# Transformer layer with three attention branches, gates and a sixteen-expert mixture

A Trainium2 kernel in Tile, and a series of changes to it. Each change is traced through the code, then its result is given.

The kernel streams 74 weight units from HBM on the SP queue, splits each into a high and a low float32r part on ScalarE and VectorE, and multiplies with three TensorE products per block into PSUM. Python generators emit the inputs of the memory, grouped-query and neighbourhood attention, the gates and the projections, while `run` interleaves attention steps and small router jobs at their yields. SBUF tiles live in pools with one slot for most tags, so many tensors follow each other in one slot, and six gate units are computed as three "couples" through shared sums and differences. `tc.manual_schedule()` leaves the instruction order to the code; the framework adds the semaphores and hands a slot on when the last access to the earlier tile is done. Router, expert gather, expert products and the final normalisation follow.

## The inputs

The reference program's inputs, by name, type and shape:

~~~text
x: float32 [1, 512, 1024]
mem: float32 [1, 256, 1024]
w_in: float32 [1, 1024, 5888]
b_gate: float32 [1, 3072]
na_rpb: float32 [1, 8, 15, 31]
gqa_q_gain: float32 [1, 64]
gqa_k_gain: float32 [1, 64]
w_mem_kv: float32 [1, 1024, 1024]
w_branch: float32 [1, 3, 512, 1024]
w_out: float32 [1, 1024, 1024]
ln1_g: float32 [1, 1024]
ln1_b: float32 [1, 1024]
w_router: float32 [1, 1024, 16]
w_gate_up: float32 [1, 16, 1024, 2048]
w_down: float32 [1, 16, 1024, 1024]
ln2_g: float32 [1, 1024]
ln2_b: float32 [1, 1024]
~~~

## The kernel

This version passes the check below. Parts that the changes do not touch are left out, as marked.

~~~python
import math
from contextlib import ExitStack
import concourse.bass as bass
import concourse.tile as tile
from concourse import mybir
from concourse.masks import make_identity
from concourse._compat import with_exitstack
F32 = mybir.dt.float32
F32R = mybir.dt.float32r
F16 = mybir.dt.float16
I32 = mybir.dt.int32
AF = mybir.ActivationFunctionType
ALU = mybir.AluOpType
AX = mybir.AxisListType
PSUM = bass.MemoryType.PSUM
P = 128
D = 1024
S = 512
KD = 8
NT = 4
NEXP = 16
CAP = 64
DN_ALPHA = 2.0 ** 0.25
LN_EPS = 1e-5
RMS_EPS = 1e-6
NEG = -1e30
RSQRT_SEED = float(0x5F3759DF)
N_UNITS = 74
RING = ("P", "PT", "B1", "E0", "A4", "A2", "A3", "A0", "B0", "A1", "A5", "A6", "A8", "VS", "raw", "G0a", "G0b", "G1a", "lo", "X",
        "A7", "G1b", "N", "bf")
ONCE = ("G1a", "G1b", "lo")
LEAVE = {"N": 10, "bf": 10}
LAST_ROWS = "bf"
OWN_ROWS = "N"
PAIRED = {"X": ("hi3", "lo2"), "N": ("hm", "hiB")}
STAY = ("Ma", "Mb", "hi", "t", "tmp", "oh", "lo", "G1a", "G1b")
QUADS = (("A3", "A0", "B0", "A1"), ("A5", "A6", "A8", "VS"), ("raw", "G0a", "G0b", "X"), ("P", "PT", "B1", "E0"))
PAIRS = tuple(q[i:i + 2] for q in QUADS for i in (0, 2)) + (("A4", "A2"),)
QUADS += PAIRS[-1:]
PLACES = QUADS[0] + QUADS[1] + QUADS[2] + ("A7", "N", "bf") + QUADS[3] + QUADS[4]
N_SINGLE = 51
N_PAIR = N_SINGLE + len(RING) - len(ONCE)
WIDTHS = ((0, 1), (N_SINGLE, 2), (N_PAIR, 4), (112, 2), (182, 1))
N_EARLY = 12
HOMES = {30: "E0", 31: "A5", 32: "A6", 33: "bf", N_UNITS - 1: "A7"}
COUPLES = range(56, 62, 2)
X_SCALE = 1024.0
A_SCALE = 16384.0
# ... lines 49 to 83 left out
def layer_kernel(ctx: ExitStack, tc: tile.TileContext, xt, xn, first0, wu, bgate, rpb, gains, wrt,
# ... lines 85 to 87 left out
    def dump(name, ap):
        if name in dbg:
            nc.sync.dma_start(dbg[name], ap)
    cp = ctx.enter_context(tc.tile_pool(name="cp", bufs=1))
    sp = ctx.enter_context(tc.tile_pool(name="sp", bufs=4, side="right"))
    rp = ctx.enter_context(tc.tile_pool(name="rp", bufs=1))
    mixers = ExitStack()
    mp = mixers.enter_context(tc.tile_pool(name="mp", bufs=1, reuse_waits="tile"))
    ps = ctx.enter_context(tc.tile_pool(name="ps", bufs=1, space=PSUM))
    ctx.enter_context(tc.manual_schedule())
    def R(tag, shape, name, dt=F32, bufs=None):
        return (rp if tag in STAY else mp).tile(shape, dt, name=name, tag=tag, bufs=bufs)
# ... lines 100 to 102 left out
    PS_BUFS = {"mm": 3, "S0": 1, "S1": 1, "T0": 1, "T1": 1, "Y": 1}
    class Halves:
        def __init__(self, a, b):
            self.t = (a, b)
# ... lines 107 to 114 left out
    def RH(tag, name, dt=F32R):
        return Halves(*(R(tag + c, [P, 4, S], name + c, dt) for c in "ab"))
    turn = {"S": 0, "T": 0}
    def PB(tag, name, shape=(P, 512), ix=None):
# ... lines 119 to 123 left out
        return ps.tile(list(shape), F32, name=name, tag=tag, bufs=PS_BUFS[tag])
    def small(shape, name, dt=F32, bufs=2):
        return sp.tile(shape, dt, name=name, tag=name, bufs=bufs)
    def hi_lo(hi, lo, src):
        nc.scalar.copy(hi, src)
        nc.vector.tensor_tensor(lo, src, hi.bitcast(F32), op=ALU.subtract)
    def rsqrt(y, v, hv, a):
        nc.vector.tensor_scalar(y.bitcast(I32), v.bitcast(I32), -0.5, RSQRT_SEED, op0=ALU.mult, op1=ALU.add)
# ... lines 132 to 136 left out
    def rsqrt_pool(y, v):
        nc.gpsimd.tensor_tensor(y, v, minus_half[:, :y.shape[-1]], op=ALU.pow)
    twins = {}
    def twin(tag, dt=F32):
        if tag not in twins:
            twins[tag] = [R(tag, [P, 2, 1024], f"{tag}_twin", dt), 0]
        t = twins[tag]
        t[1] += 1
        return t[0][:, (t[1] - 1) % 2]
    def hi_tile(i):
        return R(("hi", "hiB", "hi3")[i % 3], [P, 1024], f"whi{i}", F32R)
    class Stream:
        AHEAD_DMA = 2
        def __init__(self):
            self.nd = 0
            self.ns = 0
            self.used = 0
            self.raw = {}
            self.hl = {}
            self.stop = self.limit = COUPLES[0]
        def _dma(self):
            i = self.nd
            if 2 <= i < 10:
                if i % 2 == 0:
                    self.wide = R(("A7", "A8", "B0", "B1")[i // 2 - 1], [P, 2, 1024], f"raw{i}")
                t = self.wide[:, i % 2]
            elif i - i % 2 in COUPLES[::2]:
                if i % 2 == 0:
                    self.wide = R("B1", [P, 2, 1024], f"raw{i}")
                t = self.wide[:, i % 2]
            else:
                t = twin("raw")
            nc.sync.dma_start(t, wu[i])
            self.raw[i] = t
            self.nd += 1
            for f in after.pop(i, ()):
                f()
        def _split(self):
            i = self.ns
            if i >= self.nd:
                self._dma()
            raw = self.raw.pop(i)
            if i in HOMES:
                both = R(HOMES[i], [P, 2, 1024], f"whl{i}", F32R)
                hi, lo = both[:, 0], both[:, 1]
            else:
                hi = hi_tile(i)
                lo = lo_tile(i)
            hi_lo(hi, lo, raw)
            self.hl[i] = (hi, lo)
            self.ns += 1
        def prefetch(self, n=2):
            while self.ns < min(self.stop, self.used + n):
                self._split()
            self.ahead()
        def ahead(self):
            while self.nd < min(self.limit, self.ns + self.AHEAD_DMA):
                self._dma()
        def take(self, n=1):
            while self.ns < self.used + n:
                self._split()
            r = [self.hl.pop(self.used + j) for j in range(n)]
            self.used += n
            return r
    def lo_tile(i):
        if i % 3 == 2:
            return R("lo2", [P, 1024], f"wlo{i}", F32R)
        return twin("lo", F32R)
    after = {}
    ws = Stream()
    fr = [R(t, [P, 2, 768], f"first{j}") for j, t in enumerate(("A2", "Ma"))]
    fh = [R(t, [P, 2, 768], f"firsth{j}", F32R) for j, t in enumerate(("A3", "E0"))]
    fl = [R(t, [P, 2, 768], f"firstl{j}", F32R) for j, t in enumerate(("A4", "Mb"))]
    def first_part(t, k, o, n):
        return t[k // 4][:, (k % 4) // 2, o + (k % 2) * n:o + (k % 2) * n + n]
    class Mem:
        def __init__(self, t):
            self.t = t
        def __getitem__(self, ix):
            r = first_part(self.t, ix[1], 0, 256)
            return r[:, ix[2]] if len(ix) > 2 else r
    memh, meml = Mem(fh), Mem(fl)
    xh = RH("G0", "xh")
    xl = RH("G1", "xl")
    xr = [R("A0", [P, 4, S], "xr0"), R("A1", [P, 4, S], "xr1")]
    def load_x(c):
        nc.sync.dma_start(xr[c // 2][:, 2 * (c % 2):2 * (c % 2) + 2], xt[:, 2 * c:2 * c + 2])
    for i in range(4):
        nc.sync.dma_start(fr[i // 2][:, i % 2], first0[:, i])
    ws.nd = 1
    for _ in range(5):
        ws._dma()
# ... lines 229 to 233 left out
    ws.hl[0] = None
    ws.ns = 1
    def split_x(c):
        hi_lo(xh[:, 2 * c:2 * c + 2], xl[:, 2 * c:2 * c + 2], xr[c // 2][:, 2 * (c % 2):2 * (c % 2) + 2])
    ident = cp.tile([P, P], F32, name="ident")
    make_identity(nc, ident)
# ... lines 240 to 247 left out
    nc.sync.dma_start(gain_t, bass.AP(tensor=gains.tensor, offset=gains.offset, ap=[[0, P], [64, 2], [1, 64]]))
    nc.gpsimd.tensor_scalar(gain_t[:, 0], gain_t[:, 0], 0.125, None, op0=ALU.mult)
    mask_t = consts[:, 384:480].rearrange("p (a d) -> p a d", a=3)
    nc.sync.dma_start(mask_t, nmask)
    bg_t = consts[:, 480:504]
    nc.sync.dma_start(bg_t, bgate)
    nc.gpsimd.tensor_scalar(bg_t, bg_t, 0.5, None, op0=ALU.mult)
    table = cp.tile([P, CAP + 48], F32, name="iota_t")
    iota_t, minus_half = table[:, :CAP], table[:, CAP:CAP + NT]
    nc.gpsimd.memset(minus_half, -0.5)
    nc.sync.dma_start(iota_t, iota)
    lnT = cp.tile([P, 5, KD], F32, name="lnT")
    nc.sync.dma_start(lnT[:, :2], lnt)
    gT = cp.tile([P, KD], F32, name="gT")
# ... lines 262 to 268 left out
    def t_unit(acc, u, rh, rl):
        h = u[0].rearrange("p (k c) -> p k c", k=KD)
        lo = u[1].rearrange("p (k c) -> p k c", k=KD)
        t_piece(acc, lambda k: h[:, k], lambda k: lo[:, k], rh, rl, KD)
# ... lines 273 to 292 left out
    ST = {}
# ... lines 294 to 337 left out
    bg = []
    def then(*fs):
        return lambda: [f() for f in fs]
    def rope_stages(q, zs, nh, which):
        n = NT * nh
        z = zs.rearrange("p m (h f) -> p (m h) f", f=64)
# ... lines 344 to 349 left out
        def s1():
            nc.scalar.activation(sq, z, AF.Square)
        def s2():
            nc.vector.tensor_reduce(ss, sq, axis=AX.X, op=ALU.add)
            nc.vector.tensor_scalar(ss, ss, 1.0 / 64.0, RMS_EPS, op0=ALU.mult, op1=ALU.add)
            rsqrt(rs, ss, sh, sa)
        def s3():
            nc.vector.tensor_tensor(z, z, rs[:, :, None].to_broadcast([P, n, 64]), op=ALU.mult)
            nc.vector.tensor_tensor(z, z, gain_t[:, which, None, :].to_broadcast([P, n, 64]), op=ALU.mult)
# ... lines 359 to 388 left out
        def sq_(pair):
            hp = 2 * (q - 1) + pair
            tp = heads_T(pair)
            for h in range(2):
# ... lines 393 to 396 left out
                nc.scalar.copy(d[hb:hb + 64], src)
                nc.vector.tensor_tensor(d[lb:lb + 64], src, d[hb:hb + 64].bitcast(F32), op=ALU.subtract)
        khh, klo = ST["khh"], ST["klo"]
        if which:
            return [s1, s2, s3, then(s4a, s4b), lambda: sk(0), lambda: sk(1)]
        return [s1, s2, s3, s4a, s4b, lambda: sq_(0), lambda: sq_(1)]
    def g_gqa():
        kk = R("A7", [P, 4, S], "kk", F32R)
        b1t = R("B1", [P, 2, 1024], "vgt")
        vg = b1t[:, 0, :512].rearrange("p (m f) -> p m f", m=NT)
        ST.update(khh=kk[:, 0:2], klo=kk[:, 2:4], vg=vg, qs=(R("A4", [P, 4, S], "qs0", F32R), R("A8", [P, 4, S], "qs1", F32R)),
                  rope=(R("VS", [P, 1024], "ropesq"), b1t[:, 1]), zr=R("B0", [P, 2, 1024], "ropeout"))
        for q in range(3):
            us = ws.take(2)
            zs = ST["A5" if q % 2 else "A6"][:, 1, :512 if q == 0 else 1024].rearrange("p (m c) -> p m c", m=NT)
            for m in range(NT):
                acc = PB("mm", f"gq{q}{m}")
                n_chunk(acc[:, :256], us, xh, xl, m)
                ws.prefetch(2 if m == NT - 1 else 1)
                yield
                if q == 0:
                    nc.scalar.copy(zs[:, m], acc[:, :P])
# ... lines 419 to 422 left out
    def g_na_v():
        v = R("B0", [P, NT, S], "v_na")
        ST["v_na"] = v
        us = ws.take(4)
        for m in range(NT):
            acc = PB("mm", f"nv{m}")
            c = slice(m * P, (m + 1) * P)
            for k in range(KD):
                h, lo = (x.rearrange("p (k c) -> p k c", k=2)[:, k % 2] for x in us[k // 2])
                nc.tensor.matmul(acc, xh[:, k, c], h, start=(k == 0), stop=False)
                nc.tensor.matmul(acc, xh[:, k, c], lo, start=False, stop=False)
                nc.tensor.matmul(acc, xl[:, k, c], h, start=False, stop=(k == KD - 1))
                if k % 4 == 3:
                    if k == 3 and m:
                        ws.prefetch(min(m, 2))
                    yield
            nc.scalar.copy(v[:, m], acc)
        vs = R("VS", [P, 3, S], "v_shift")
        ST["v_shift"] = vs
        nc.sync.dma_start(vs[0:64], v[64:128, 0:3])
        nc.sync.dma_start(vs[64:128], v[0:64, 1:4])
    def quarter(t, c):
        return t[:, :, c * 256:c * 256 + 256]
    mixed = {}
    xq = []
    def load_x_again():
        for h in range(2):
            xq.append(R(("A5", "A6")[h], [P, 4, S], f"xq{h}"))
            nc.sync.dma_start(xq[h], xt[:, 4 * h:4 * h + 4])
    def mix_sum(*which):
        x11, x12, x21, x22 = (quarter(xq[h], c) for h in range(2) for c in range(2))
        if 1 in which:
            t12 = R("A7", [P, 2, 4, 256], "mix12")
            mixed["sums"] = {1: t12[:, 0], 2: t12[:, 1], 3: x12}
        t = mixed["sums"]
        for i, a, b in ((1, x12, x11), (2, x22, t[1]), (3, x22, x12)):
            if i in which:
                nc.gpsimd.tensor_tensor(t[i], a, b, op=ALU.subtract)
    def mix_split(*which):
        for i in which:
            t = mixed["sums"][i]
            both = R(("E0", "A4", "A7")[i - 1], [P, 2, 4, 256], f"mx{i}", F32R)
            mixed[f"t{i}"] = both[:, 0], both[:, 1]
            nc.scalar.copy(both[:, 0], t)
            nc.gpsimd.tensor_tensor(both[:, 1], t, both[:, 0].bitcast(F32), op=ALU.subtract)
    def mix_raw():
        t4 = ST["kept"][:, :1024].rearrange("p (k c) -> p k c", k=4)
        x21 = [quarter(x.t[1], 0).bitcast(F32) for x in (xh, xl)]
        t2 = [t.bitcast(F32) for t in mixed["t2"]]
        nc.vector.tensor_tensor(t4, x21[0], t2[0], op=ALU.subtract)
        nc.vector.tensor_tensor(t4, t4, x21[1], op=ALU.add)
        nc.vector.tensor_tensor(t4, t4, t2[1], op=ALU.subtract)
        mixed["raw4"] = t4
    def mix_last():
        mixed["t4"] = quarter(xh.t[0], 1), quarter(xl.t[0], 1)
        hi_lo(*mixed["t4"], mixed.pop("raw4"))
        mixed["x11"] = quarter(xh.t[0], 0), quarter(xl.t[0], 0)
        for c in range(2):
            mixed[f"x2{c + 1}"] = quarter(xh.t[1], c), quarter(xl.t[1], c)
    class Couple:
        def __init__(self, p):
            self.p = p
            ws.ahead()
            i = COUPLES[p]
            self.a, self.b = (ws.raw.pop(j).rearrange("p (h c) -> p h c", h=2) for j in (i, i + 1))
            self.cells = {}
            self.sums = ST["kept"][:, 1024:].rearrange("p (h c) -> p h c", h=2)
        def cell(self, n, src):
            i = "acb".index(n)
            if self.p % 2 == 0:
                both = R(("A2", "A0", "A3")[i], [P, 2, 1024], f"whl{self.p}{n}", F32R)
                hl = both[:, 0], both[:, 1]
            else:
                lo = R("lo2", [P, 1024], f"wlo{self.p}{n}", F32R) if i == 2 else twins["lo"][0][:, i]
                hl = R(("hi", "hiB", "hi3")[i], [P, 1024], f"whi{self.p}{n}", F32R), lo
            hi_lo(*hl, src.rearrange("p h c -> p (h c)"))
            self.cells[n] = hl
        def sums_pool(self):
            a, b, t = self.a, self.b, self.sums
            nc.gpsimd.tensor_tensor(t[:, 0], b[:, 0], b[:, 1], op=ALU.add)
            nc.gpsimd.tensor_tensor(b[:, 0], a[:, 0], b[:, 0], op=ALU.subtract)
        def first(self):
            self.cell("a", self.a)
            nc.vector.tensor_tensor(self.sums[:, 1], self.sums[:, 0], self.a[:, 0], op=ALU.subtract)
        def second(self):
            self.cell("c", self.sums)
        def third(self):
            self.cell("b", self.b)
        def last_sum(self):
            nc.vector.tensor_tensor(self.a[:, 1], self.a[:, 1], self.sums[:, 1], op=ALU.subtract)
        def fourth(self):
            self.cells["d"] = tuple(ST["rest"][:, self.p % 2, i] for i in range(2))
            hi_lo(*self.cells["d"], self.a[:, 1])
    def block(acc, cell, half, x, first=False, last=False):
        wh, wl = (w[:, half * 512:half * 512 + 512].rearrange("p (k c) -> p k c", k=4) for w in cell)
        th, tl = mixed[x]
        for k in range(4):
            nc.tensor.matmul(acc, wh[:, k], th[:, k], start=first and k == 0, stop=False)
            nc.tensor.matmul(acc, wh[:, k], tl[:, k], start=False, stop=False)
            nc.tensor.matmul(acc, wl[:, k], th[:, k], start=False, stop=last and k == 3)
    def g_couple(name, c, nxt, evx, evy):
        cells = c.cells
        x, y = (PB("mm", f"{name}{i}") for i in "xy")
        x0, x1, y0, y1 = x[:, :256], x[:, 256:], y[:, :256], y[:, 256:]
        xs, ys = ST["kept"][:, :512], ST["kept"][:, 512:1024]
        nxt(0)
        block(x0, cells["a"], 0, "x11", first=True)
        block(x1, cells["c"], 0, "t1", last=True)
        nc.scalar.copy(xs, x)
        nxt(1)
        block(y0, cells["c"], 1, "t2", first=True)
        block(y1, cells["b"], 1, "t4", last=True)
        nc.scalar.copy(ys, y)
        for eng, i, j in ((nc.vector, ys[:, :256], xs[:, :256]), (nc.vector, xs[:, 256:], ys[:, :256]),
                          (nc.gpsimd, ys[:, 256:], ys[:, :256])):
            eng.tensor_tensor(i, i, j, op=ALU.add)
        nxt(2)
        yield
        block(x0, cells["a"], 1, "x21", first=True)
        block(x1, cells["d"], 0, "x22", last=True)
        nc.vector.tensor_tensor(x, x, xs, op=ALU.add)
        evx(x)
        block(y0, cells["b"], 0, "t3", first=True, last=True)
        nc.vector.tensor_tensor(y1, y0, xs[:, 256:], op=ALU.add)
        nc.vector.tensor_tensor(y0, y0, ys[:, 256:], op=ALU.add)
        nxt(3)
        evy(y)
        nxt(4)
        yield
    def gate_out(g, j, dst):
        return lambda acc: nc.scalar.activation(dst(), acc, AF.Tanh, bias=bg_t[:, g * 8 + j:g * 8 + j + 1], scale=0.5)
    def gate_piece(g, j, dst):
        u, = ws.take()
        ws.prefetch()
        acc = PB("mm", f"gate{g}{j}")
        t_unit(acc, u, xh, xl)
        return lambda: gate_out(g, j, dst)(acc)
    def proj_piece(u, jj, yh, yl, nm):
        acc = PB("mm", nm)
        h = u[0].rearrange("p (k c) -> p k c", k=4)[:, :, jj * P:(jj + 1) * P]
        lo = u[1].rearrange("p (k c) -> p k c", k=4)[:, :, jj * P:(jj + 1) * P]
        t_piece(acc, lambda k: h[:, k], lambda k: lo[:, k], yh, yl, 4)
        return acc
    def g_branch(g, first, pre=None):
        if first:
            ST["macc"] = RH("M", "macc", F32)
        macc = ST["macc"]
        for jp in range(4):
            th = []
            for jj in range(2):
                t = hm[:, :S] if jj else R("t", [P, S], f"th{g}{jp}{jj}")
                th.append(t)
                ev = gate_piece(g, 2 * jp + jj, lambda t=t: t)
                yield
                ev()
            u, = ws.take()
            ws.prefetch()
            for jj in range(2):
                j = 2 * jp + jj
                acc = proj_piece(u, jj, *ST[f"y{g}"], f"pr{g}{j}")
                yield
                if first:
                    nc.vector.scalar_tensor_tensor(macc[:, j], th[jj], 1.0, acc, op0=ALU.add, op1=ALU.mult)
                else:
                    tmp = R("tmp", [P, S], f"tm{g}{j}", bufs=2)
                    nc.vector.scalar_tensor_tensor(tmp, th[jj], 1.0, acc, op0=ALU.add, op1=ALU.mult)
                    nc.gpsimd.tensor_tensor(macc[:, j], macc[:, j], tmp, op=ALU.add)
            if pre:
                yield from pre(jp)
    def g_na_qk(hp):
        if hp == 0:
            ST["nqk"] = R("A0", [P, 4, S], "nqk", F32R)
            ST["nklo"] = R("A1", [P, 2, S], "nklo", F32R)
        st, klo = ST["nqk"], ST["nklo"]
        for i in range(2):
            u, = ws.take()
            ws.prefetch()
            acc = PB("mm", f"nqk{hp}{i}")
            t_unit(acc, u, xh, xl)
            yield
            for h in range(2):
                hb = 64 * h
                lb = 64 - hb
                src = acc[hb:hb + 64]
                if i == 0:
                    q = st[:, h]
                    nc.scalar.activation(q[hb:hb + 64], src, AF.Copy, scale=0.125)
                    nc.vector.scalar_tensor_tensor(q[lb:lb + 64], src, 0.125, q[hb:hb + 64].bitcast(F32),
                                                   op0=ALU.mult, op1=ALU.subtract)
                else:
                    k = st[:, 2 + h]
                    nc.scalar.copy(k[hb:hb + 64], src)
                    nc.scalar.copy(k[lb:lb + 64], src)
                    for o in (hb, lb):
                        nc.vector.tensor_tensor(klo[o:o + 64, h], src, k[o:o + 64].bitcast(F32), op=ALU.subtract)
    def g_na_gates():
        sg = ST["sg"] = []
        def place(j):
            def f():
                if j % 4 == 0:
                    sg.append(R(("A8", "VS")[j // 4], [P, 4, S], f"sg{j // 4}"))
                return sg[j // 4][:, j % 4]
            return f
        ST["kept"] = R("A1", [P, 2048], "kept")
        c, ws.limit = None, N_UNITS
        for j in range(2):
            ev = gate_piece(0, j, place(j))
            if j == 0:
                c = Couple(0)
                c.sums_pool()
                c.first()
                mix_raw()
            else:
                c.second()
                c.third()
            yield
            ev()
        mix_last()
        ST["rest"] = R("B0", [P, 2, 2, 512], "rest", F32R)
        c.last_sum()
        c.fourth()
        for p in range(3):
            ws.ns = ws.used = COUPLES[p] + 2
            if p < 2:
                n = Couple(p + 1)
                nxt = [n.sums_pool, n.first, n.second, n.third, then(n.last_sum, n.fourth)]
            else:
                ws.stop = N_UNITS
                nxt = [lambda n=n: ws.prefetch(n) for n in (0, 1, 1, 2, 2)]
            yield from g_couple(f"gate0{p}", c, lambda i: nxt[i](), *(gate_out(0, j, place(j)) for j in (2 * p + 2, 2 * p + 3)))
            c = n
    def recip_norm(pt, sm, heads):
        rc = small([P, 2], "rc")
        nc.vector.reciprocal(rc, sm)
        for h in range(2):
            nc.vector.tensor_scalar(heads(h), heads(h), rc[:, h:h + 1], None, op0=ALU.mult)
    class MemUnit:
        GROUP = 1
        def __init__(self, hp, m):
            self.hp, self.m = hp, m
        def S(self):
            self.s = PB("S", f"ms{self.hp}{self.m}", (P, 2, 256))
            for h in range(2):
                hh = 2 * self.hp + h
# ... lines 667 to 671 left out
        def soft(self):
# ... lines 673 to 676 left out
            for h in range(2):
                nc.scalar.activation(self.p[:, h], self.s[:, h], AF.Exp, bias=nm[:, h:h + 1],
                                     accum_out=self.sm[:, h:h + 1])
        def norm(self):
            recip_norm(self.p, self.sm, lambda h: self.p[:, h])
        def T(self):
            self.t = PB("T", f"mt{self.hp}{self.m}", (P, 4, P))
            for i in range(4):
                nc.tensor.transpose(self.t[:, i], self.p[:, i // 2, (i % 2) * P:(i % 2 + 1) * P], ident)
        def tev(self):
            self.pt = twin("PT")[:, :512].rearrange("p (k c) -> p k c", k=4)
            nc.vector.tensor_copy(self.pt, self.t)
# ... lines 689 to 695 left out
        def yev(self, _):
            yh, yl = ST["y2"]
            d = (slice(None), slice(2 * self.hp, 2 * self.hp + 2), slice(self.m * P, (self.m + 1) * P))
            hi_lo(yh[d], yl[d], self.y)
    class GqaUnit:
        GROUP = 2
        def __init__(self, hp, m):
            self.hp, self.m = hp, m
# ... lines 704 to 713 left out
        def soft(self):
# ... lines 715 to 717 left out
            for h in range(2):
                nc.vector.tensor_reduce(nm[:, h:h + 1], self.s[h], axis=AX.X, op=ALU.max, negate=True)
                nc.scalar.activation(self.p[:, h], self.s[h], AF.Exp, bias=nm[:, h:h + 1],
                                     accum_out=self.sm[:, h:h + 1])
        def norm(self):
            recip_norm(self.p, self.sm, lambda h: self.p[:, h])
# ... lines 724 to 730 left out
        def tev(self):
            self.pt = twin("PT").rearrange("p (h k c) -> p h k c", h=2, k=4)
            nc.vector.tensor_copy(self.pt[:, 0], self.t[0])
            nc.scalar.copy(self.pt[:, 1], self.t[1])
        def PV(self, group):
            self.y = PB("Y", f"gy{self.hp}{self.m}")
            kvh = self.hp // 2
            for j, u in enumerate(group):
                for kc in range(4):
                    for h in range(2):
                        nc.tensor.matmul(self.y[h * 64:h * 64 + 64, j * P:(j + 1) * P],
                                         ST["vg"][:, kc, kvh * 64:kvh * 64 + 64], u.pt[:, h, kc],
                                         start=(kc == 0), stop=(kc == 3))
        def yev(self, group):
            yh, yl = ST["y1"]
            n = len(group) * P
            d = (slice(None), self.hp, slice(self.m * P, self.m * P + n))
            hi_lo(yh[d], yl[d], self.y[:, :n])
    def na_bias(hp):
        bf = R("bf", [P, 2, 8, 48], f"bf{hp}")
        for bq in range(2):
            for c in range(8):
                p0 = bq * 64 + c
                nc.sync.dma_start(bf[p0:p0 + 57:8], bass.AP(
                    tensor=rpb.tensor, offset=rpb.offset + 2 * hp * 8 * 63 + 15 - 8 * bq - c,
                    ap=[[64 * 63, 8], [63, 16], [1, 48]]))
        bm = R("A8" if hp % 2 == 0 else "B1", [P, 2, 3, 256], f"bm{hp}")
        for ty in range(3):
            for h in range(2):
                nc.gpsimd.tensor_tensor(
                    bm[:, h, ty].rearrange("p (b r c) -> p r b c", b=4, r=8),
                    bf[:, h, :, 16 - 8 * ty:48 - 8 * ty].rearrange("p r (b c) -> p r b c", b=4),
                    mask_t[:, ty, None, :].to_broadcast([P, 8, 32]).rearrange("p r (b c) -> p r b c", b=4),
                    op=ALU.add)
        ST[f"bm{hp}"] = bm
    class NaUnit:
        BLK = (0, 1, 3, 4)
        GROUP = 2
        def __init__(self, hp, cp2):
            self.hp, self.cp2 = hp, cp2
            self.id = f"{hp}{cp2}"
        def S(self):
            self.s = [PB("S", f"ns{self.id}{h}", (P, 2, 256)) for h in range(2)]
            for i in range(2):
                cb = 2 * self.cp2 + i
# ... lines 776 to 781 left out
        def soft(self):
# ... lines 783 to 786 left out
            for h in range(2):
                nc.vector.tensor_tensor(self.p[:, h], self.s[h], bm[:, h, self.cp2:self.cp2 + 2], op=ALU.add)
                nc.vector.tensor_reduce(nm[:, h], self.p[:, h], axis=AX.X, op=ALU.max, negate=True)
                for i in range(2):
                    nc.scalar.activation(self.p[:, h, i], self.p[:, h, i], AF.Exp, bias=nm[:, h, i:i + 1],
                                         accum_out=self.sm[:, h, i:i + 1])
        def norm(self):
# ... lines 794 to 804 left out
        def tev(self):
            self.pt = twin("PT").rearrange("p (h k c) -> p h k c", h=2, k=4)
            nc.vector.tensor_copy(self.pt[:, 0], self.t[0])
            nc.scalar.copy(self.pt[:, 1], self.t[1])
        def PV(self, group):
            self.y = PB("Y", f"ny{self.id}", (P, 4, P))
            for u in group:
                u.products(self.y[:, 2 * (u.cp2 - self.cp2):])
# ... lines 813 to 830 left out
        def __init__(self):
            self.units = []
            self.last = None
            self.ready = []
        def add(self, us):
            self.units += us
        def step(self):
            u = self.units.pop(0) if self.units else None
            a, b = self.last, self.ready
            if u is None and a is None and not b:
                return False
            if b and len(b) < b[0].GROUP and (u or a):
                b = []
            if u:
                u.S()
            if b and b[0].GROUP > 1:
                b[0].PV(b)
            if a:
                a.T()
            if b and b[0].GROUP == 1:
                b[0].PV(b)
            if u:
                u.soft()
            if a:
                a.tev()
            if u:
                u.norm()
            if b:
                b[0].yev(b)
                self.ready = []
            if a:
                self.ready = self.ready + [a]
            self.last = u
            return True
        def drain(self):
            while self.step():
                pass
    at = Attn()
    def run(gen, every=0.0, delay=0):
        acc = -every * delay
        for _ in gen:
            acc += every
            while acc >= 1.0:
                acc -= 1.0
                at.step()
            if bg:
                bg.pop(0)()
    class Ring:
        def __init__(self):
# ... lines 880 to 888 left out
            self.limit = N_SINGLE
        def group(self, groups, limit):
            self.limit = limit
            self.pairs = {t: (f"W{PAIRS.index(g[:2])}", 2048 * len(g), 2048 * j) for g in groups for j, t in enumerate(g)}
            self.upto(len(self.order))
        def place(self, tags, name):
            if self.pairs and tags[0] in self.pairs:
                tag, size, at = self.pairs[tags[0]]
                if at == 0:
                    self.wide = R(tag, [P, size], name)
                return self.wide[:, at:at + 2048 * len(tags)]
            return R(tags[0], [P, 2048], name)
# ... lines 901 to 922 left out
        def upto(self, n):
            while self.loads and self.n < n and self.free.issuperset(self.loads[0][1]) and self.n < self.limit:
                self.load()
        def more(self, limit):
            self.upto(min(limit, self.n + 1))
        def get(self, *key):
            return self.t.pop(key)
# ... lines 930 to 935 left out
    for i in range(3):
        after[N_UNITS - 12 + i] = [lambda: ring.more(3)]
    after[N_UNITS - 8] = [lambda: ring.more(10)] * 4
    after[N_UNITS - 7] = [lambda: ring.more(10)] * 3
    run(g_mem())
    ST["y2"] = (R("A0", [P, 4, S], "ymh", F32R), R("A1", [P, 4, S], "yml", F32R))
    at.add([MemUnit(hp, m) for hp in range(2) for m in range(NT)])
    run(g_gqa(), 0.85)
    at.drain()
    dump("ymh", ST["y2"][0].bitcast(F32))
    ST["y1"] = (R("A2", [P, 4, S], "ygh", F32R), R("A3", [P, 4, S], "ygl", F32R))
    at.add([GqaUnit(hp, m) for hp in range(4) for m in range(NT)])
    run(g_branch(2, True), 1.0, 4)
    run(g_na_v(), 1.0)
    at.drain()
    load_x_again()
    mix_sum(1, 2)
    na_bias(0)
    mix_sum(3)
    run(g_na_qk(0))
    mix_split(1, 2)
    at.add([NaUnit(0, i) for i in range(2)])
    dump("vg", ST["vg"]); dump("v_na", ST["v_na"])
    dump("ygh", ST["y1"][0].bitcast(F32))
    def between(jp):
        if jp == 0:
            mix_split(3)
            ST["y0"] = (R("A5", [P, 4, S], "ynh", F32R), R("A6", [P, 4, S], "ynl", F32R))
        while at.units:
            at.step()
        if jp < 3:
            na_bias(jp + 1)
            yield from g_na_qk(jp + 1)
            at.add([NaUnit(jp + 1, i) for i in range(2)])
    run(g_branch(1, False, between), 0.5)
    rt = R("bf", [P, 32, 64], "rt")
    aff, pos = (cp.tile([P, NT, NEXP], F32, name=n) for n in ("aff", "pos"))
    wr_t = rt[:, 12:14].rearrange("p a (k e) -> p (a k) e", e=NEXP)
    nc.sync.dma_start(wr_t, wrt)
    lnr = rt[:32, 14:16].rearrange("p a b -> p (a b)")
    nc.sync.dma_start(lnr, lnp.rearrange("a (j n) -> (a j) n", n=P))
    top = rt[:48, 16]
    msk = rt[:, 18].bitcast(F16).rearrange("p (m a e) -> p m a e", m=NT, a=2)
    ones_h = rt[:, 19].bitcast(F16)
    id32 = cp.tile([64, 32], F32R, name="id32")
    lnhl = cp.tile([64, P], F32R, name="lnhl")
    def ln_split():
        for i in (0, 32):
            nc.scalar.copy(id32[i:i + 32], ident[i:i + 32, i:i + 32])
        hi_lo(lnhl[0:32], lnhl[32:64], lnr)
    cnt = rt[:, 2:4].rearrange("p a (m e) -> p m a e", m=NT)
    st_all = rt[:, 5:7].rearrange("p a b -> p (a b)")[:, :96].rearrange("p (m q s) -> p m q s", m=NT, q=4)
    ones_f = rt[:, 7:9].rearrange("p a b -> p (a b)")
    nc.gpsimd.memset(ones_f, 1.0)
    lgA = rt[:, 9].rearrange("p (m e) -> p m e", m=NT)
    rb = rt[:, 10][:, :NEXP]
    wsum = rt[:, 10][:, NEXP:3 * NEXP].rearrange("p (a e) -> p a e", a=2)
    nc.gpsimd.memset(ones_h, 1.0)
    wg_t = rt[:, 2:4].rearrange("p a (k e) -> p (a k) e", e=NEXP)
    wb_t = rt[:, 0:2].rearrange("p a (k e) -> p (a k) e", e=NEXP)
    wg_g = rt[:, 27:31].rearrange("p a b -> p (a b)").rearrange("p (k e) -> p k e", e=32)
    nc.gpsimd.memset(wg_g, 0.0)
    fold = rt[:, 31, :NEXP]
    wps = []
# ... lines 1000 to 1004 left out
    def router_sums():
        wps.append(PB("S", "wps")[:, :2 * NEXP])
        nc.tensor.matmul(wps[0], ones_f, wsum.rearrange("p a e -> p (a e)"), start=True, stop=True)
    def router_centre():
        nc.vector.tensor_copy(rb, wps[0][:, NEXP:])
        nc.vector.scalar_tensor_tensor(wg_g[:, :, :NEXP], wps[0][:, None, :NEXP].to_broadcast([P, KD, NEXP]), -1.0 / D, wg_t,
                                       op0=ALU.mult, op1=ALU.add)
    bg.extend([lambda: None, router_scale, lambda: None, router_sums, router_centre, ln_split])
    run(g_na_gates(), 1.0)
    at.drain()
    dump("ynh", ST["y0"][0].bitcast(F32))
    dump("macc", ST["macc"])
    mhl = [R(t, [P, 2, KD, P], f"mhl{m}", F32R) for m, t in enumerate(("G0a", "G0b", "G1a", "G1b"))]
    macc = ST["macc"]
    def g_na_proj():
        for jp in range(4):
            u, = ws.take()
            ws.prefetch()
            for jj in range(2):
                j = 2 * jp + jj
                acc = proj_piece(u, jj, *ST["y0"], f"pr0{j}")
                yield
# ... lines 1027 to 1036 left out
    def load_x1(h):
        X1.append(R("M" + "ab"[h], [P, 2, D], f"x1{h}"))
        nc.sync.dma_start(X1[h], xn[:, 2 * h:2 * h + 2])
    def x1(m):
        return X1[m // 2][:, m % 2]
# ... lines 1042 to 1048 left out
    XT, LG = {}, {}
# ... lines 1050 to 1067 left out
    def r_fold(m):
        LG[m] = PB("mm", f"lg{m}")
        for k0 in (0, 4):
            nc.tensor.matmul(LG[m][:, :NEXP], lgT[m, k0], fold, start=(k0 == 0), stop=(k0 == 4))
# ... lines 1072 to 1077 left out
    def wo_evac(m, acc, c0, n, q):
        x = x1(m)[:, c0:c0 + n]
        nc.vector.scalar_tensor_tensor(x, x, 2.0 * DN_ALPHA, acc[:, :n], op0=ALU.mult, op1=ALU.add)
        nc.vector.bn_stats(st_all[:, m, q], x)
# ... lines 1082 to 1116 left out
    def parts(mp):
        t = X1[mp].bitcast(F16)
        return t[:, :, :D], t[:, :, D:]
    def part(i, m):
        return parts(m // 2)[i][:, m % 2]
    normed = {}
    COLS = [slice(h * 512, h * 512 + 512) for h in range(2)]
# ... lines 1124 to 1136 left out
    def x1_low(m):
        for t, c in zip(normed.pop(m), COLS):
            nc.gpsimd.tensor_tensor(part(1, m)[:, c], t, part(0, m)[:, c], op=ALU.subtract)
# ... lines 1140 to 1180 left out
    def steps(*gens):
        for g in gens:
            next(g, None)
    def all_of(g):
        for _ in g:
            pass
    def keep_warm(n, bank="T"):
        warm2 = PB(bank, "warm2")
        for _ in range(n):
            nc.tensor.matmul(warm2[:, :P], ident, ident, start=True, stop=True)
# ... lines 1191 to 1204 left out
    f2 = affinity((2,))
    def third():
        r_fold(2)
        steps(f2, seg, seg, f2, seg, seg, seg)
# ... lines 1209 to 1225 left out
    aff3 = cp.tile([P, NT, NEXP, 3], F16, name="aff3")
# ... lines 1227 to 1249 left out
    cnp = PB("S", "cnp", (P, NT, 2, NEXP))
    def count(a, b, block, first=False):
        nc.tensor.matmul(a.rearrange("p m a e -> p (m a e)"), tri_t[:, block], b.rearrange("p m a e -> p (m a e)"),
                         start=first, stop=False)
# ... lines 1254 to 1261 left out
    def positions(e):
        nc.vector.tensor_tensor(cnt[:, :, :, e], cnp[:, :, :, e], msk[:, :, :, e], op=ALU.mult)
        nc.vector.tensor_tensor(pos[:, :, e], cnt[:, :, 0, e], cnt[:, :, 1, e], op=ALU.add)
    positions(slice(0, 2))
    split_aff()
    id16 = cp.tile([P, P], F16, name="id16")
    nc.scalar.copy(id16, ident)
    dump("pos", pos)
    OH, XS, GW = {}, {}, {}
    E = NEXP - 1
# ... lines 1272 to 1290 left out
    SIDES = (slice(0, 64), slice(64, 128))
# ... lines 1292 to 1318 left out
    def gather(pr):
        for f in range(KD):
            gather_block(pr, f)
        gather_gates(pr)
    GU, HT, YP = {}, {}, {}
# ... lines 1324 to 1361 left out
    def half_transpose(h, t, i):
# ... lines 1363 to 1365 left out
        nc.scalar.copy(t[:, 2 * i:2 * i + 2], tp[:, 2 * i:2 * i + 2])
    def products(e, ys, first, hooks={}):
        hT = HT.pop(e)
        for k in range(4):
# ... lines 1370 to 1390 left out
    GT = {}
# ... lines 1392 to 1398 left out
    ACC = {}
    def acc_of(m):
        if m // 2 not in ACC:
            ACC[m // 2] = R("G1a" if m < 2 else "G1b", [P, 2, D], f"acc{m // 2}")
        return ACC[m // 2][:, m % 2]
# ... lines 1404 to 1410 left out
        def __init__(self):
            self.row = {}
        def rows(self, i, banks=(("mm", None), ("mm", None))):
            for h, (bank, ix) in enumerate(banks):
                self.row[i, h] = ln_row(i, h, f"r1{i}{h}", bank, ix)[:, None, :].to_broadcast([P, 2, 512])
        def part(self, mp, h):
            acc_of(2 * mp)
            return ACC[mp][:, :, h * 512:(h + 1) * 512]
        def add(self, h):
            c = slice(h * 512, (h + 1) * 512)
            for mp in range(2):
                hi, lo = parts(mp)
                nc.vector.tensor_tensor(self.part(mp, h), hi[:, :, c], lo[:, :, c], op=ALU.add)
# ... lines 1424 to 1443 left out
    HALVES = [(slice(o * 64, o * 64 + 64), slice(o * 512, o * 512 + 512)) for o in range(2)]
# ... lines 1445 to 1486 left out
    class Rows:
        def __init__(self):
            self.sums, self.sq = (late_small(2 * NT).rearrange("p (o m) -> p o m", o=2) for _ in range(2))
            self.nm, self.v, self.y = (late_small(NT) for _ in range(3))
# ... lines 1491 to 1512 left out
        def spread_match(self, t, mp):
            nc.scalar.copy(t[:, CAP:2 * CAP], mp)
            for i in (0, 2):
                nc.gpsimd.tensor_scalar(t[:, i * CAP:(i + 1) * CAP], iota_t, 0.0, None, op0=ALU.mult)
        def add_match(self, t, ys):
            for y in ys:
                for o, (_, c) in enumerate(HALVES):
                    nc.tensor.matmul(ST["fin"], t[:, (1 - o) * CAP:(3 - o) * CAP], y[:, c], start=False, stop=False)
# ... lines 1521 to 1536 left out
        def take(self, m):
            for r, c in HALVES:
                nc.tensor.matmul(ST["fin"][r], ST["pick"][:, m], acc_of(m)[:, c], start=(m == 0), stop=False)
        def centre(self, m):
            x = acc_of(m)
            nc.vector.scalar_tensor_tensor(x, x, self.nm[:, m:m + 1], ST["g2"], op0=ALU.add, op1=ALU.mult)
# ... lines 1543 to 1576 left out
    for e in range(NEXP):
# ... lines 1578 to 1584 left out
        elif e < NEXP - 2:
            odd = e % 2
            if e == 3:
                mixers.close()
                wide = ExitStack()
                mp = wide.enter_context(tc.tile_pool(name="wp", bufs=1, reuse_waits="tile"))
# ... lines 1591 to 1626 left out
            if e == 4:
                wide.close()
                mp = ctx.enter_context(tc.tile_pool(name="qp", bufs=1, reuse_waits="tile"))
# ... lines 1630 to 1678 left out
def _perm(a):
    return a.reshape(8, 8, 8, -1).swapaxes(0, 1).reshape(512, -1)
def _down_slots(w):
    import numpy as np
    return w.reshape(NEXP, 4, 2, 128, 1024).swapaxes(2, 3).reshape(NEXP, 4, 128, 2048)
# ... lines 1684 to 1691 left out
def _prep(inp):
# ... lines 1693 to 1700 left out
    def tu(w, c):
        return w[:, c:c + 128].reshape(8, 128, 128).swapaxes(0, 1).reshape(128, 1024)
    def nu(w, c, h):
        return w[h * 512:(h + 1) * 512, c:c + 256].reshape(4, 128, 256).swapaxes(0, 1).reshape(128, 1024)
    def wide(w, c, kp):
        return w[kp * 256:(kp + 1) * 256, c:c + 512].reshape(2, 128, 512).swapaxes(0, 1).reshape(128, 1024)
    def pu(g, jp):
        return w_br[g][:, jp * 256:(jp + 1) * 256].reshape(4, 128, 256).swapaxes(0, 1).reshape(128, 1024)
    gate = lambda g, j: tu(w_in, 2816 + g * 1024 + j * 128)
# ... lines 1710 to 1764 left out
_ORDER = ("xt", "xn", "first0", "wu", "bgate", "rpb", "gains", "wrt", "lnp", "lnt", "wst", "csn", "nmask", "tri", "iota")
def kernel(**inputs):
# ... lines 1767 to 1772 left out
    for name in _ORDER:
        a = np.ascontiguousarray(prep[name])
        arrays[f"in_{name}"] = a
        args.append(nc.dram_tensor(f"in_{name}", a.shape, mybir.dt.from_np(a.dtype), kind="ExternalInput").ap())
    args.append(nc.dram_tensor("out_0", (128, 4, 1024), F32, kind="ExternalOutput").ap())
# ... lines 1778 to 1783 left out
~~~

## The check

Each version is built for the chip and then run in the instruction-level simulator with its race detector on. The run must end, and the outputs must be finite and agree with the reference within bounds. A version can fail by a data race (a PSUM bank conflict among them), a semaphore race, a deadlock, NaN or inf, wrong values, a read of memory that it has not written, or a refusal by the build. The simulator fills memory that was never written with NaN and refuses most reads of bytes that still belong to an earlier tile. Tile gives a tile its slot at its first write; tiles of one tag take their slots in the order in which the code first writes them, while other ready work may be reordered; a deadlock over slots is found when the kernel is built.

## Change 1, to the kernel above

~~~diff
--- before.py
+++ after.py
@@ -153,7 +153,7 @@
             self.used = 0
             self.raw = {}
             self.hl = {}
-            self.stop = self.limit = COUPLES[0]
+            self.stop = COUPLES[0]
         def _dma(self):
             i = self.nd
             if 2 <= i < 10:
@@ -190,7 +190,7 @@
                 self._split()
             self.ahead()
         def ahead(self):
-            while self.nd < min(self.limit, self.ns + self.AHEAD_DMA):
+            while self.nd < min(N_UNITS, self.ns + self.AHEAD_DMA):
                 self._dma()
         def take(self, n=1):
             while self.ns < self.used + n:
@@ -449,29 +449,23 @@
         for h in range(2):
             xq.append(R(("A5", "A6")[h], [P, 4, S], f"xq{h}"))
             nc.sync.dma_start(xq[h], xt[:, 4 * h:4 * h + 4])
-    def mix_sum(*which):
+    def mix_x():
         x11, x12, x21, x22 = (quarter(xq[h], c) for h in range(2) for c in range(2))
-        if 1 in which:
-            t12 = R("A7", [P, 2, 4, 256], "mix12")
-            mixed["sums"] = {1: t12[:, 0], 2: t12[:, 1], 3: x12}
-        t = mixed["sums"]
-        for i, a, b in ((1, x12, x11), (2, x22, t[1]), (3, x22, x12)):
-            if i in which:
-                nc.gpsimd.tensor_tensor(t[i], a, b, op=ALU.subtract)
-    def mix_split(*which):
-        for i in which:
-            t = mixed["sums"][i]
-            both = R(("E0", "A4", "A7")[i - 1], [P, 2, 4, 256], f"mx{i}", F32R)
+        t12 = R("A7", [P, 2, 4, 256], "mix12")
+        t1, t2 = t12[:, 0], t12[:, 1]
+        t4 = spare.rearrange("p (k c) -> p k c", k=4)
+        def split(i, tag, t):
+            both = R(tag, [P, 2, 4, 256], f"mx{i}", F32R)
             mixed[f"t{i}"] = both[:, 0], both[:, 1]
             nc.scalar.copy(both[:, 0], t)
             nc.gpsimd.tensor_tensor(both[:, 1], t, both[:, 0].bitcast(F32), op=ALU.subtract)
-    def mix_raw():
-        t4 = ST["kept"][:, :1024].rearrange("p (k c) -> p k c", k=4)
-        x21 = [quarter(x.t[1], 0).bitcast(F32) for x in (xh, xl)]
-        t2 = [t.bitcast(F32) for t in mixed["t2"]]
-        nc.vector.tensor_tensor(t4, x21[0], t2[0], op=ALU.subtract)
-        nc.vector.tensor_tensor(t4, t4, x21[1], op=ALU.add)
-        nc.vector.tensor_tensor(t4, t4, t2[1], op=ALU.subtract)
+        nc.vector.tensor_tensor(t1, x12, x11, op=ALU.subtract)
+        nc.vector.tensor_tensor(t2, x22, t1, op=ALU.subtract)
+        nc.vector.tensor_tensor(t4, x21, t2, op=ALU.subtract)
+        nc.vector.tensor_tensor(x12, x22, x12, op=ALU.subtract)
+        split(1, "E0", t1)
+        split(2, "A4", t2)
+        split(3, "A7", x12)
         mixed["raw4"] = t4
     def mix_last():
         mixed["t4"] = quarter(xh.t[0], 1), quarter(xl.t[0], 1)
@@ -533,22 +527,20 @@
         block(y0, cells["c"], 1, "t2", first=True)
         block(y1, cells["b"], 1, "t4", last=True)
         nc.scalar.copy(ys, y)
-        for eng, i, j in ((nc.vector, ys[:, :256], xs[:, :256]), (nc.vector, xs[:, 256:], ys[:, :256]),
-                          (nc.gpsimd, ys[:, 256:], ys[:, :256])):
-            eng.tensor_tensor(i, i, j, op=ALU.add)
+        for i, j in ((ys[:, :256], xs[:, :256]), (xs[:, 256:], ys[:, :256]), (ys[:, 256:], ys[:, :256])):
+            nc.gpsimd.tensor_tensor(i, i, j, op=ALU.add)
         nxt(2)
         yield
         block(x0, cells["a"], 1, "x21", first=True)
         block(x1, cells["d"], 0, "x22", last=True)
         nc.vector.tensor_tensor(x, x, xs, op=ALU.add)
+        nxt(3)
+        block(y0, cells["b"], 0, "t3", first=True, last=True)
+        yield
         evx(x)
-        block(y0, cells["b"], 0, "t3", first=True, last=True)
         nc.vector.tensor_tensor(y1, y0, xs[:, 256:], op=ALU.add)
         nc.vector.tensor_tensor(y0, y0, ys[:, 256:], op=ALU.add)
-        nxt(3)
         evy(y)
-        nxt(4)
-        yield
     def gate_out(g, j, dst):
         return lambda acc: nc.scalar.activation(dst(), acc, AF.Tanh, bias=bg_t[:, g * 8 + j:g * 8 + j + 1], scale=0.5)
     def gate_piece(g, j, dst):
@@ -624,14 +616,13 @@
                 return sg[j // 4][:, j % 4]
             return f
         ST["kept"] = R("A1", [P, 2048], "kept")
-        c, ws.limit = None, N_UNITS
+        c = None
         for j in range(2):
             ev = gate_piece(0, j, place(j))
             if j == 0:
                 c = Couple(0)
                 c.sums_pool()
                 c.first()
-                mix_raw()
             else:
                 c.second()
                 c.third()
@@ -645,10 +636,10 @@
             ws.ns = ws.used = COUPLES[p] + 2
             if p < 2:
                 n = Couple(p + 1)
-                nxt = [n.sums_pool, n.first, n.second, n.third, then(n.last_sum, n.fourth)]
+                nxt = [then(n.sums_pool, n.first), n.second, n.third, then(n.last_sum, n.fourth)]
             else:
                 ws.stop = N_UNITS
-                nxt = [lambda n=n: ws.prefetch(n) for n in (0, 1, 1, 2, 2)]
+                nxt = [lambda: ws.prefetch(1), lambda: None, lambda: ws.prefetch(2), lambda: None]
             yield from g_couple(f"gate0{p}", c, lambda i: nxt[i](), *(gate_out(0, j, place(j)) for j in (2 * p + 2, 2 * p + 3)))
             c = n
     def recip_norm(pt, sm, heads):
@@ -747,7 +738,7 @@
             d = (slice(None), self.hp, slice(self.m * P, self.m * P + n))
             hi_lo(yh[d], yl[d], self.y[:, :n])
     def na_bias(hp):
-        bf = R("bf", [P, 2, 8, 48], f"bf{hp}")
+        bf = bias[:, :768].rearrange("p (h r c) -> p h r c", h=2, r=8)
         for bq in range(2):
             for c in range(8):
                 p0 = bq * 64 + c
@@ -948,19 +939,17 @@
     run(g_branch(2, True), 1.0, 4)
     run(g_na_v(), 1.0)
     at.drain()
+    bias = R("bf", [P, 2048], "bias")
+    spare = bias[:, 768:1792]
     load_x_again()
-    mix_sum(1, 2)
     na_bias(0)
-    mix_sum(3)
     run(g_na_qk(0))
-    mix_split(1, 2)
+    mix_x()
     at.add([NaUnit(0, i) for i in range(2)])
     dump("vg", ST["vg"]); dump("v_na", ST["v_na"])
     dump("ygh", ST["y1"][0].bitcast(F32))
+    ST["y0"] = (R("A5", [P, 4, S], "ynh", F32R), R("A6", [P, 4, S], "ynl", F32R))
     def between(jp):
-        if jp == 0:
-            mix_split(3)
-            ST["y0"] = (R("A5", [P, 4, S], "ynh", F32R), R("A6", [P, 4, S], "ynl", F32R))
         while at.units:
             at.step()
         if jp < 3:
~~~

The change drops the stream's `limit`, gathers the mix sums and splits into `mix_x`, keeps `raw4` beside the bias rows in one `bias` tile, and reorders `g_couple`. Two things are to be checked: whether `bias` can give the "bf" slot to `rt` given where `mix_last` reads `raw4`, and whether `raw56` can take "B1" given where the units read `bm3`.

`bias` takes the only "bf" slot (`bufs=1`) at the first DMA of `na_bias(0)`, and `mix_x` puts `raw4` in its columns 768 to 1791. The last reads are the `hi_lo` of `mix_last`, inside `g_na_gates`. `rt` is written before that generator runs, by `nc.sync.dma_start(wr_t, wrt)` and by `nc.gpsimd.memset(ones_f, 1.0)`. One slot exists and `bias` holds it.

Under `tc.manual_schedule()`, `sums_pool` follows that memset on GpSimd, `c.second()` copies `self.sums` on ScalarE, and the copy of `raw4` follows there. The Trainium skill (PSUM — Partial Sum Buffer) calls these queues strict FIFO. So the memset waits for `bias`, `sums_pool` for the memset, the `sums` copy for `sums_pool`, and the read that frees `bias` for that copy.

Without `limit`, `raw56` is loaded when unit 52 is taken (`ns` 55, `nd` 57), before both `NaUnit(3, i)` read `bm3` in "B1". Those reads need nothing queued behind that DMA, so its wait ends. The "bf" circle never opens.

Verdict: it deadlocks.

Result: the version deadlocked.

~~~text
DeadlockException: Deadlock detected!
Tile rt_3501 (needed by I-3504, InstDMACopy from kernel.py::963) is waiting for a slot of tag 'bf' of pool 'mp' (bufs=1); all of that tag's slots are held by bias_2362.
If the tiles on a line above must be live at the same time, raise bufs= for their tag or give some of them another tag.
  line 1767, in kernel: with tile.TileContext(nc) as tc:
~~~

## Change 2, to the kernel above

~~~diff
--- before.py
+++ after.py
@@ -449,29 +449,23 @@
         for h in range(2):
             xq.append(R(("A5", "A6")[h], [P, 4, S], f"xq{h}"))
             nc.sync.dma_start(xq[h], xt[:, 4 * h:4 * h + 4])
-    def mix_sum(*which):
+    def mix_x():
         x11, x12, x21, x22 = (quarter(xq[h], c) for h in range(2) for c in range(2))
-        if 1 in which:
-            t12 = R("A7", [P, 2, 4, 256], "mix12")
-            mixed["sums"] = {1: t12[:, 0], 2: t12[:, 1], 3: x12}
-        t = mixed["sums"]
-        for i, a, b in ((1, x12, x11), (2, x22, t[1]), (3, x22, x12)):
-            if i in which:
-                nc.gpsimd.tensor_tensor(t[i], a, b, op=ALU.subtract)
-    def mix_split(*which):
-        for i in which:
-            t = mixed["sums"][i]
-            both = R(("E0", "A4", "A7")[i - 1], [P, 2, 4, 256], f"mx{i}", F32R)
+        t12 = R("A7", [P, 2, 4, 256], "mix12")
+        t1, t2 = t12[:, 0], t12[:, 1]
+        t4 = spare.rearrange("p (k c) -> p k c", k=4)
+        def split(i, tag, t):
+            both = R(tag, [P, 2, 4, 256], f"mx{i}", F32R)
             mixed[f"t{i}"] = both[:, 0], both[:, 1]
             nc.scalar.copy(both[:, 0], t)
             nc.gpsimd.tensor_tensor(both[:, 1], t, both[:, 0].bitcast(F32), op=ALU.subtract)
-    def mix_raw():
-        t4 = ST["kept"][:, :1024].rearrange("p (k c) -> p k c", k=4)
-        x21 = [quarter(x.t[1], 0).bitcast(F32) for x in (xh, xl)]
-        t2 = [t.bitcast(F32) for t in mixed["t2"]]
-        nc.vector.tensor_tensor(t4, x21[0], t2[0], op=ALU.subtract)
-        nc.vector.tensor_tensor(t4, t4, x21[1], op=ALU.add)
-        nc.vector.tensor_tensor(t4, t4, t2[1], op=ALU.subtract)
+        nc.vector.tensor_tensor(t1, x12, x11, op=ALU.subtract)
+        nc.vector.tensor_tensor(t2, x22, t1, op=ALU.subtract)
+        nc.vector.tensor_tensor(t4, x21, t2, op=ALU.subtract)
+        nc.vector.tensor_tensor(x12, x22, x12, op=ALU.subtract)
+        split(1, "E0", t1)
+        split(2, "A4", t2)
+        split(3, "A7", x12)
         mixed["raw4"] = t4
     def mix_last():
         mixed["t4"] = quarter(xh.t[0], 1), quarter(xl.t[0], 1)
@@ -533,22 +527,20 @@
         block(y0, cells["c"], 1, "t2", first=True)
         block(y1, cells["b"], 1, "t4", last=True)
         nc.scalar.copy(ys, y)
-        for eng, i, j in ((nc.vector, ys[:, :256], xs[:, :256]), (nc.vector, xs[:, 256:], ys[:, :256]),
-                          (nc.gpsimd, ys[:, 256:], ys[:, :256])):
-            eng.tensor_tensor(i, i, j, op=ALU.add)
+        for i, j in ((ys[:, :256], xs[:, :256]), (xs[:, 256:], ys[:, :256]), (ys[:, 256:], ys[:, :256])):
+            nc.gpsimd.tensor_tensor(i, i, j, op=ALU.add)
         nxt(2)
         yield
         block(x0, cells["a"], 1, "x21", first=True)
         block(x1, cells["d"], 0, "x22", last=True)
         nc.vector.tensor_tensor(x, x, xs, op=ALU.add)
+        nxt(3)
+        block(y0, cells["b"], 0, "t3", first=True, last=True)
+        yield
         evx(x)
-        block(y0, cells["b"], 0, "t3", first=True, last=True)
         nc.vector.tensor_tensor(y1, y0, xs[:, 256:], op=ALU.add)
         nc.vector.tensor_tensor(y0, y0, ys[:, 256:], op=ALU.add)
-        nxt(3)
         evy(y)
-        nxt(4)
-        yield
     def gate_out(g, j, dst):
         return lambda acc: nc.scalar.activation(dst(), acc, AF.Tanh, bias=bg_t[:, g * 8 + j:g * 8 + j + 1], scale=0.5)
     def gate_piece(g, j, dst):
@@ -631,7 +623,6 @@
                 c = Couple(0)
                 c.sums_pool()
                 c.first()
-                mix_raw()
             else:
                 c.second()
                 c.third()
@@ -645,10 +636,10 @@
             ws.ns = ws.used = COUPLES[p] + 2
             if p < 2:
                 n = Couple(p + 1)
-                nxt = [n.sums_pool, n.first, n.second, n.third, then(n.last_sum, n.fourth)]
+                nxt = [then(n.sums_pool, n.first), n.second, n.third, then(n.last_sum, n.fourth)]
             else:
                 ws.stop = N_UNITS
-                nxt = [lambda n=n: ws.prefetch(n) for n in (0, 1, 1, 2, 2)]
+                nxt = [lambda: ws.prefetch(1), lambda: None, lambda: ws.prefetch(2), lambda: None]
             yield from g_couple(f"gate0{p}", c, lambda i: nxt[i](), *(gate_out(0, j, place(j)) for j in (2 * p + 2, 2 * p + 3)))
             c = n
     def recip_norm(pt, sm, heads):
@@ -747,7 +738,7 @@
             d = (slice(None), self.hp, slice(self.m * P, self.m * P + n))
             hi_lo(yh[d], yl[d], self.y[:, :n])
     def na_bias(hp):
-        bf = R("bf", [P, 2, 8, 48], f"bf{hp}")
+        bf = bias[:, :768].rearrange("p (h r c) -> p h r c", h=2, r=8)
         for bq in range(2):
             for c in range(8):
                 p0 = bq * 64 + c
@@ -948,19 +939,17 @@
     run(g_branch(2, True), 1.0, 4)
     run(g_na_v(), 1.0)
     at.drain()
+    bias = R("bf", [P, 2048], "bias")
+    spare = bias[:, 768:1792]
     load_x_again()
-    mix_sum(1, 2)
     na_bias(0)
-    mix_sum(3)
     run(g_na_qk(0))
-    mix_split(1, 2)
+    mix_x()
     at.add([NaUnit(0, i) for i in range(2)])
     dump("vg", ST["vg"]); dump("v_na", ST["v_na"])
     dump("ygh", ST["y1"][0].bitcast(F32))
+    ST["y0"] = (R("A5", [P, 4, S], "ynh", F32R), R("A6", [P, 4, S], "ynl", F32R))
     def between(jp):
-        if jp == 0:
-            mix_split(3)
-            ST["y0"] = (R("A5", [P, 4, S], "ynh", F32R), R("A6", [P, 4, S], "ynl", F32R))
         while at.units:
             at.step()
         if jp < 3:
~~~

The change gathers the mix sums and splits into `mix_x`, keeps `raw4` beside the bias rows in one `bias` tile, and reorders `g_couple`, leaving the stream's `limit` alone. Two things are to be checked: whether `x` holds its sums across the moved `yield` until `evx`, and whether `rt` can get the "bf" slot from `bias` given where `mix_last` reads `raw4`.

`x` and `y` are two tiles of tag "mm", which has three slots. After `block(x1, cells["d"], 0, "x22", last=True)` the VectorE add leaves the sums in `x`. Then `nxt(3)` writes only SBUF or does nothing, and `block(y0, ...)` writes the other tile. A tile's release depends on all its accessors, and `evx(x)` is one, so nothing emitted at the `yield` can be given that slot. `x` holds.

"bf" has one slot. `bias` holds it from `na_bias(0)` on, with `raw4` in `spare`, until the `hi_lo` of `mix_last` in `g_na_gates`. Before that generator runs, `nc.sync.dma_start(wr_t, wrt)` needs the slot for `rt`. `limit` stays at 56 until `g_na_gates` raises it, so units 56 and 57 are loaded on the same SP queue afterwards. A DMA's wait is spent on the issuing sequencer, as the Trainium skill (DMA: Bandwidth & Descriptors) states, so they are not issued. `c.first()` copies `self.a`, unit 56, on ScalarE, ahead of `mix_last`'s copy of `raw4`. The `rt` DMA waits for that copy, and that copy waits behind the `rt` DMA.

Verdict: it deadlocks.

Result: the version deadlocked.

~~~text
DeadlockException: Deadlock detected!
Tile rt_3498 (needed by I-3501, InstDMACopy from kernel.py::963) is waiting for a slot of tag 'bf' of pool 'mp' (bufs=1); all of that tag's slots are held by bias_2362.
If the tiles on a line above must be live at the same time, raise bufs= for their tag or give some of them another tag.
  line 1767, in kernel: with tile.TileContext(nc) as tc:
~~~

## Change 3, to the kernel above

~~~diff
--- before.py
+++ after.py
@@ -449,22 +449,21 @@
         for h in range(2):
             xq.append(R(("A5", "A6")[h], [P, 4, S], f"xq{h}"))
             nc.sync.dma_start(xq[h], xt[:, 4 * h:4 * h + 4])
-    def mix_sum(*which):
+    def mix_x():
         x11, x12, x21, x22 = (quarter(xq[h], c) for h in range(2) for c in range(2))
-        if 1 in which:
-            t12 = R("A7", [P, 2, 4, 256], "mix12")
-            mixed["sums"] = {1: t12[:, 0], 2: t12[:, 1], 3: x12}
-        t = mixed["sums"]
-        for i, a, b in ((1, x12, x11), (2, x22, t[1]), (3, x22, x12)):
-            if i in which:
-                nc.gpsimd.tensor_tensor(t[i], a, b, op=ALU.subtract)
-    def mix_split(*which):
-        for i in which:
-            t = mixed["sums"][i]
-            both = R(("E0", "A4", "A7")[i - 1], [P, 2, 4, 256], f"mx{i}", F32R)
+        t12 = R("A7", [P, 2, 4, 256], "mix12")
+        t1, t2 = t12[:, 0], t12[:, 1]
+        def split(i, tag, t):
+            both = R(tag, [P, 2, 4, 256], f"mx{i}", F32R)
             mixed[f"t{i}"] = both[:, 0], both[:, 1]
             nc.scalar.copy(both[:, 0], t)
             nc.gpsimd.tensor_tensor(both[:, 1], t, both[:, 0].bitcast(F32), op=ALU.subtract)
+        nc.vector.tensor_tensor(t1, x12, x11, op=ALU.subtract)
+        nc.vector.tensor_tensor(t2, x22, t1, op=ALU.subtract)
+        nc.vector.tensor_tensor(x12, x22, x12, op=ALU.subtract)
+        split(1, "E0", t1)
+        split(2, "A4", t2)
+        split(3, "A7", x12)
     def mix_raw():
         t4 = ST["kept"][:, :1024].rearrange("p (k c) -> p k c", k=4)
         x21 = [quarter(x.t[1], 0).bitcast(F32) for x in (xh, xl)]
@@ -533,22 +532,20 @@
         block(y0, cells["c"], 1, "t2", first=True)
         block(y1, cells["b"], 1, "t4", last=True)
         nc.scalar.copy(ys, y)
-        for eng, i, j in ((nc.vector, ys[:, :256], xs[:, :256]), (nc.vector, xs[:, 256:], ys[:, :256]),
-                          (nc.gpsimd, ys[:, 256:], ys[:, :256])):
-            eng.tensor_tensor(i, i, j, op=ALU.add)
+        for i, j in ((ys[:, :256], xs[:, :256]), (xs[:, 256:], ys[:, :256]), (ys[:, 256:], ys[:, :256])):
+            nc.gpsimd.tensor_tensor(i, i, j, op=ALU.add)
         nxt(2)
         yield
         block(x0, cells["a"], 1, "x21", first=True)
         block(x1, cells["d"], 0, "x22", last=True)
         nc.vector.tensor_tensor(x, x, xs, op=ALU.add)
+        nxt(3)
+        block(y0, cells["b"], 0, "t3", first=True, last=True)
+        yield
         evx(x)
-        block(y0, cells["b"], 0, "t3", first=True, last=True)
         nc.vector.tensor_tensor(y1, y0, xs[:, 256:], op=ALU.add)
         nc.vector.tensor_tensor(y0, y0, ys[:, 256:], op=ALU.add)
-        nxt(3)
         evy(y)
-        nxt(4)
-        yield
     def gate_out(g, j, dst):
         return lambda acc: nc.scalar.activation(dst(), acc, AF.Tanh, bias=bg_t[:, g * 8 + j:g * 8 + j + 1], scale=0.5)
     def gate_piece(g, j, dst):
@@ -645,10 +642,10 @@
             ws.ns = ws.used = COUPLES[p] + 2
             if p < 2:
                 n = Couple(p + 1)
-                nxt = [n.sums_pool, n.first, n.second, n.third, then(n.last_sum, n.fourth)]
+                nxt = [then(n.sums_pool, n.first), n.second, n.third, then(n.last_sum, n.fourth)]
             else:
                 ws.stop = N_UNITS
-                nxt = [lambda n=n: ws.prefetch(n) for n in (0, 1, 1, 2, 2)]
+                nxt = [lambda: ws.prefetch(1), lambda: None, lambda: ws.prefetch(2), lambda: None]
             yield from g_couple(f"gate0{p}", c, lambda i: nxt[i](), *(gate_out(0, j, place(j)) for j in (2 * p + 2, 2 * p + 3)))
             c = n
     def recip_norm(pt, sm, heads):
@@ -747,7 +744,7 @@
             d = (slice(None), self.hp, slice(self.m * P, self.m * P + n))
             hi_lo(yh[d], yl[d], self.y[:, :n])
     def na_bias(hp):
-        bf = R("bf", [P, 2, 8, 48], f"bf{hp}")
+        bf = bias[:, :768].rearrange("p (h r c) -> p h r c", h=2, r=8)
         for bq in range(2):
             for c in range(8):
                 p0 = bq * 64 + c
@@ -948,19 +945,17 @@
     run(g_branch(2, True), 1.0, 4)
     run(g_na_v(), 1.0)
     at.drain()
+    bias = R("bf", [P, 2048], "bias")
+    spare = bias[:, 768:1792]
     load_x_again()
-    mix_sum(1, 2)
     na_bias(0)
-    mix_sum(3)
     run(g_na_qk(0))
-    mix_split(1, 2)
+    mix_x()
     at.add([NaUnit(0, i) for i in range(2)])
     dump("vg", ST["vg"]); dump("v_na", ST["v_na"])
     dump("ygh", ST["y1"][0].bitcast(F32))
+    ST["y0"] = (R("A5", [P, 4, S], "ynh", F32R), R("A6", [P, 4, S], "ynl", F32R))
     def between(jp):
-        if jp == 0:
-            mix_split(3)
-            ST["y0"] = (R("A5", [P, 4, S], "ynh", F32R), R("A6", [P, 4, S], "ynl", F32R))
         while at.units:
             at.step()
         if jp < 3:
~~~

The change gathers the mix sums and splits into `mix_x`, puts every `bf` in one `bias` tile, leaves `mix_raw` writing to `kept`, and reorders `g_couple`. Two things are to be checked: whether all reads of `bias` precede the first write of `rt` in "bf", and whether `n.fourth`, called earlier, leaves intact the part of `ST["rest"]` that the current couple reads.

Each `na_bias` call issues 16 DMAs into columns 0 to 767 of `bias`, then six GpSimd adds read them into `bm`. All four calls use one tile, so its access history orders a call's DMAs after the adds of the call before. `na_bias(0)` stands before `run(g_na_qk(0))`, and 1 to 3 run in `between`, inside `run(g_branch(1, False, between), 0.5)`. `spare` is never accessed, and `mix_raw` writes `kept`. `nc.sync.dma_start(wr_t, wrt)`, the first write of `rt`, follows that `run`. The six adds of `na_bias(3)` are the last reads and need nothing of `rt`, so the single "bf" slot passes on.

`fourth` writes `ST["rest"][:, self.p % 2, i]`. While couple `p` runs, `n` is couple `p + 1`, so it writes the other index. The current couple's one use of "d", `block(x1, cells["d"], 0, "x22", last=True)`, also stands before `nxt(3)`. Couple 2 returns to index 0, which couple 0 read a whole `g_couple` earlier. The `rest` data stays intact.

Verdict: it passes the check.

Result: the version passed the check.

## Change 4, on top of change 3

~~~diff
--- before.py
+++ after.py
@@ -744,7 +744,7 @@
             d = (slice(None), self.hp, slice(self.m * P, self.m * P + n))
             hi_lo(yh[d], yl[d], self.y[:, :n])
     def na_bias(hp):
-        bf = bias[:, :768].rearrange("p (h r c) -> p h r c", h=2, r=8)
+        bf = R("bf", [P, 2, 8, 48], f"bf{hp}")
         for bq in range(2):
             for c in range(8):
                 p0 = bq * 64 + c
@@ -945,8 +945,6 @@
     run(g_branch(2, True), 1.0, 4)
     run(g_na_v(), 1.0)
     at.drain()
-    bias = R("bf", [P, 2048], "bias")
-    spare = bias[:, 768:1792]
     load_x_again()
     na_bias(0)
     run(g_na_qk(0))
~~~

The change removes the shared `bias` tile and its `spare` view, and gives each `na_bias` call its own "bf" tile again. Two things are to be checked: whether any code that still runs needs `bias` or `spare` to be defined, and whether each "bf" tile, from `bf0` to `rt`, has had its last read before the next one is first written.

In the version it starts from, the tile `bias` is used in two places: in `na_bias`, which now calls `R("bf", [P, 2, 8, 48], f"bf{hp}")`, and in the removed line that made `spare`. `mix_x` works in `t12` and `xq`, and `mix_raw` puts `raw4` in `ST["kept"][:, :1024]`. No remaining line reads a variable `bias` or `spare`, so nothing is undefined.

"bf" has one slot and receives `bf0`, `bf1`, `bf2`, `bf3` and `rt` in that order. Each `bf` is filled by 16 DMAs and read by six GpSimd adds in the same `na_bias` call. The next call, or the `wr_t` DMA, comes later in the code. Afterwards only `bm` is used. The adds need a `bm` slot too: `bm2` follows `bm0` in "A8", and `bm3` follows `bm1` in "B1". `while at.units:` steps the earlier units through `soft` before each `na_bias` in `between`, so those slots come free. No read of a `bf` tile depends on its successor, so each hands the slot on.

Verdict: it passes the check.

Result: the version passed the check.
